# Two-layer trunk: delta-rule branch, top-k attention branch, gates, feed-forward

A Trainium2 kernel in Tile, and a series of changes to it. Each change is traced through the code, then its result is given.

Each layer projects the gained activations X with weights that are split into a high and a low float32r part, accumulating in PSUM through `dense` and `tokproj`. The eight PSUM banks are divided among three pools, called here by their tags: "acc" with three slots, "g" with two and "x" with three, each tile filling one bank. TensorE does the projections and most transposes, ScalarE and VectorE move the results to SBUF and do the elementwise work, and GpSimd forms the powers and some masked products. `gdn` runs the delta-rule recurrence chunk by chunk, carrying the state in two alternating 512-column parts of the upper half of `gt10`. Tile orders everything by the reads and writes of each tile and by the slots of each tag.

## The inputs

The reference program's inputs, by name, type and shape:

~~~text
x: float32 [1, 512, 1024]
meta_tokens: float32 [16, 1024]
norm_mix: float32 [2, 1024]
w_in: float32 [2, 1024, 3408]
conv_a: float32 [2, 4, 1536]
a_log: float32 [2, 4]
dt_bias: float32 [2, 4]
a_out_norm: float32 [2, 128]
q_norm: float32 [2, 128]
k_norm: float32 [2, 128]
kidx_norm: float32 [2, 64]
w_branch_a: float32 [2, 512, 1024]
w_branch_b: float32 [2, 512, 1024]
w_gate: float32 [2, 1024, 2048]
b_gate: float32 [2, 2048]
w_out: float32 [2, 1024, 1024]
norm_ffn: float32 [2, 1024]
w_up: float32 [2, 1024, 5632]
conv_ffn: float32 [2, 3, 2816]
w_down: float32 [2, 2816, 1024]
~~~

## The kernel

This version passes the check below. Parts that the changes do not touch are left out, as marked.

~~~python
import math
from contextlib import ExitStack
import numpy as np
import concourse.bacc as bacc
import concourse.bass as bass
import concourse.tile as tile
from concourse import mybir
from concourse.bass_utils import run_bass_kernel_spmd
F32 = mybir.dt.float32
F32R = mybir.dt.float32r
AF = mybir.ActivationFunctionType
ALU = mybir.AluOpType
PSUM = bass.MemoryType.PSUM
DRAM = bass.MemoryType.DRAM
L, D, T, NM, SEQ = 2, 1024, 528, 16, 512
KT = D // 128
FF = 2816
FT = FF // 128
EPS = 1e-6
BIG = 1e30
WC = 4
NACC, NG = 3, 2
SEL = -3e38
INV = -2e38
V_CONVA, V_CONVF, V_BG, V_AON = 0, 48, 114, 130
V_QN, V_KN, V_KI, V_ALOG, V_DT, V_END = 131, 259, 387, 451, 455, 459
C_ID = 0
C_ONE = 128
C_TRI = 256
C_MK = C_TRI + 192
C_LM = C_MK + 128
C_I64 = C_LM + 384
C_M0 = C_I64 + 64
C_PW = C_M0 + 144
C_END = C_PW + 16
E_CA, E_SA, E_CI, E_SI = 0, 320, 640, 800
E_TRI = 960
E_TOT = E_TRI + 384
E_SEL = E_TOT + 384
E_END = E_SEL + 384
def _rope(dim):
    e = (np.arange(0, dim, 2, dtype=np.float32) / np.float32(dim)).astype(np.float64)
    inv = np.float32(1) / np.power(10000.0, e).astype(np.float32)
    ang = (np.arange(T, dtype=np.float32)[:, None] * inv[None, :]).astype(np.float64)
    return np.cos(ang).astype(np.float32), np.sin(ang).astype(np.float32)
def _tok(t):
    out = np.zeros((128, 5) + t.shape[1:], np.float32)
    out[:, 0] = t[:128]
    for i in range(4):
        out[:, i + 1] = t[NM + 128 * i:NM + 128 * i + 128]
    return out
def _consts():
    c = np.zeros((128, C_END), np.float32)
# ... lines 54 to 81 left out
    c[:, C_PW:C_PW + 16] = -0.5
    return c, e
def trunk(tc, a, dbg=None):
    nc = tc.nc
    es = ExitStack()
    with es:
        _trunk(es, tc, nc, a, dbg or (lambda *x: None))
def _trunk(es, tc, nc, a, dump):
    pool = lambda n, b, **k: es.enter_context(tc.tile_pool(name=n, bufs=b, **k))
    p1 = pool("p1", 1)
    pw = pool("pw", 2)
    p2 = pool("p2", 2)
    acc_p = pool("acc", NACC, space=PSUM)
    g_p = pool("gp", NG, space=PSUM)
    x_p = pool("xp", 8 - NACC - NG, space=PSUM)
    dr = pool("dr", 1, space=DRAM)
    V, S, G, PE = nc.vector, nc.scalar, nc.gpsimd, nc.tensor
    mul, add, sub, mx, mn = ALU.mult, ALU.add, ALU.subtract, ALU.max, ALU.min
    def sm(shape, name="sm", tag="x"):
        t = {"x": x_p, "g": g_p, "acc": acc_p}[tag].tile([128, 512], F32, tag=tag, name=name)
        n = int(np.prod(shape[1:]))
        v = t[:shape[0], :n]
        if len(shape) == 2:
            return v
        names = "abcd"[:len(shape) - 1]
        return v.rearrange("p (%s) -> p %s" % (" ".join(names), " ".join(names)),
                           **{k: s for k, s in zip(names, shape[1:])})
    def acc():
        return [acc_p.tile([128, 512], F32, tag="acc", name="acc") for _ in range(2)]
    cst = p1.tile([128, C_END], F32, name="cst")
    gains = p1.tile([128, 16 * L], F32, name="gains")
    hsrc = [a["h0"][:, k, :] for k in range(KT)]
    ident = cst[:, C_ID:C_ID + 128]
    ones = cst[:, C_ONE:C_ONE + 128]
    mneg = cst[:, C_PW:C_PW + 16]
    def cc(o, n):
        return cst[:, o:o + n]
    vecs = []
    def load_vec(l):
        v = p1.tile([128, V_END], F32, tag="vec", name=f"vec{l}")
        nc.scalar.dma_start(v, a["vec"][l])
        vecs.append(v)
    class Norm:
        def __init__(self, l, which):
            self.off = 16 * l + 8 * which
            self.x = []
            self.sq = p1.tile([128, T], F32, tag="sqacc", name="sqacc")
        def feed(self, k, hk, t0=0):
            g = gains[:, self.off + k:self.off + k + 1]
            x = p1.tile([128, 2, T], F32R, tag=f"X{k}", name=f"X{k}")
            S.activation(x[:, 0, t0:], hk[:, t0:], AF.Copy, scale=g)
            V.scalar_tensor_tensor(x[:, 1, t0:], hk[:, t0:], g, x[:, 0, t0:].bitcast(F32), op0=mul, op1=sub)
            self.x.append(x)
            if k == 0:
                S.activation(self.sq[:, t0:], hk[:, t0:], AF.Square)
            else:
                t = p2.tile([128, T], F32, tag="th", name="sqt", bufs=2)
                S.activation(t[:, t0:], hk[:, t0:], AF.Square)
                V.tensor_tensor(self.sq[:, t0:], self.sq[:, t0:], t[:, t0:], op=add)
        def stats(self, t0=0, tag="x"):
            ps = sm([128, 5], "nps", tag)
            st = p1.tile([128, 5], F32, tag="st", name="st", bufs=2)
            if t0:
                V.memset(self.sq[:, :t0], 1.0)
            for i in range(5):
                o = 0 if i == 0 else NM + 128 * (i - 1)
                PE.matmul(ps[:, i:i + 1], self.sq[:, o:o + 128], ones[:, :1], start=True, stop=True)
            ms = p1.tile([128, 5], F32, tag="ms", name="ms", bufs=2)
            V.tensor_scalar(ms, ps, 1.0 / D, EPS, op0=mul, op1=add)
            G.tensor_tensor(st, ms, mneg[:, :5], op=ALU.pow)
            rb = p1.tile([128, T], F32, tag="rb", name="rb")
            b0, b1 = sm([128, 400], "rbp", tag), sm([128, 128], "rbp", tag)
            for i in range(5):
                n = NM if i == 0 else 128
                o = b1 if i == 4 else b0[:, 0 if i == 0 else NM + 128 * (i - 1):][:, :n]
                PE.matmul(o, st[:, i:i + 1].to_broadcast([128, 128]), ident[:, :n], start=True, stop=True)
            S.activation(rb[:, :400], b0, AF.Copy)
            S.activation(rb[:, 400:], b1, AF.Copy)
            self.st, self.rb = st, rb
    def weights(src, n):
        w = pw.tile([128, WC * 128], F32, tag="wst", name="wst", bufs=3)
        nc.sync.dma_start(w[:, :n], src)
        h = pw.tile([128, WC * 128], F32R, tag="wh", name="wh")
        lo = pw.tile([128, WC * 128], F32R, tag="wl", name="wl")
        S.activation(h[:, :n], w[:, :n], AF.Copy)
        V.tensor_tensor(lo[:, :n], w[:, :n], h[:, :n].bitcast(F32), op=sub)
        return h, lo
    def dense(src, kts, rhs, t0, n):
        ps = acc()
        for k0 in range(0, kts, WC):
            kn = min(WC, kts - k0)
            h, lo = weights(src[:, k0 * 128:(k0 + kn) * 128], kn * 128)
            for j in range(2):
                for k in range(kn):
                    kk = k0 + k
                    ws = slice(k * 128, k * 128 + 128)
                    for w, part in ((h, 0), (h, 1), (lo, 0)):
                        x = rhs(kk, part)
                        PE.matmul(ps[j][:, :n], w[:, ws], x[:, t0 + j * n:t0 + (j + 1) * n],
                                  start=(kk == 0 and w is h and part == 0), stop=(kk == kts - 1 and w is lo))
        return [(ps[j][:, :n], slice(t0 + j * n, t0 + (j + 1) * n)) for j in range(2)]
    def bc(ap, shape):
        return ap.to_broadcast(shape)
    def layer(l, nm):
        nonlocal hsrc
        vec = vecs[l]
        last = l == L - 1
        t0, hn = (12, 258) if last else (0, 264)
        X = nm.x
        def vc(o, n=1):
            return vec[:, o:o + n]
        Q = lambda i, shape, dt=F32, name=None: p1.tile(shape, dt, tag=f"Q{i}", name=name or f"Q{i}")
        def tokproj(src, cols, tts, banks):
            for kk in range(KT):
                h, lo = weights(src[:, kk * cols:(kk + 1) * cols], cols)
                for k in range(1):
                    for w, part in ((h, 0), (h, 1), (lo, 0)):
                        for tt, b in zip(tts, banks):
                            o = 0 if tt == 0 else NM + 128 * (tt - 1)
                            PE.matmul(b, X[kk][:, part, o:o + 128], w[:, k * cols:(k + 1) * cols],
                                      start=(kk == 0 and w is h and part == 0), stop=(kk == KT - 1 and w is lo))
        banks = lambda n, m, name: [sm([128, n], f"{name}{i}", "g" if i < NG else "x") for i in range(m)]
        mb = banks(336, 5, "misc")
        tokproj(a["w_misc"][l], 336, range(5), mb)
        nm.stats(0, "acc")
        st, rb = nm.st, nm.rb
        dump(f"st{l}", st)
        kq = [Q(i, [128, 8, 4, 64], name=f"kq{i}") for i in range(2)]
        va = Q(2, [128, 2, 8, 2, 64], name="va")
        kq0 = p1.tile([128, 2, 4, 64], F32, tag="kq0", name="kq0")
        va0 = p1.tile([128, 2, 2, 64], F32, tag="va0", name="va0")
# ... lines 213 to 215 left out
        def aproj(h):
            hh, hp = h // 2, h % 2
            for kind in range(4):
                ps = dense(a["w_a"][l, 4 * kind + h], KT, lambda k, part: X[k][:, part], 0, 264)
                cs = p2.tile([128, T + 3], F32, tag="cs", name="cs", bufs=2)
                th = p2.tile([128, T], F32, tag="th", name="th", bufs=2)
# ... lines 222 to 225 left out
                if kind < 3:
                    cv = p2.tile([128, T], F32, tag="cv", name="cv", bufs=2)
                    cw = V_CONVA + 4 * (4 * kind + h)
                    S.activation(cv, cs[:, 0:T], AF.Copy, scale=vc(cw))
                    for i in range(1, 4):
                        V.scalar_tensor_tensor(cv, cs[:, i:i + T], vc(cw + i), cv, op0=mul, op1=add)
                else:
                    cv = cs[:, 3:3 + T]
                S.activation(th, cv, AF.Tanh, scale=0.5)
# ... lines 235 to 255 left out
        vt = p1.tile([128, 5, 128], F32, tag="vt", name="vt")
        kT = p1.tile([128, T], F32, tag="kT", name="kT")
        ikT = p1.tile([128, SEQ], F32, tag="ikT", name="ikT")
        iwt = p1.tile([128, 5, 8], F32, tag="iwt", name="iwt")
        ab = p1.tile([128, 5, 8], F32, tag="ab", name="ab")
        ss = p1.tile([128, 5, 2], F32, tag="kss", name="kss")
        mis = Q(8, [128, 5, 208], name="mis")
        ms_t = []
        for tt in range(5):
# ... lines 265 to 271 left out
            jk = p2.tile([128, 128], F32, tag="junk", name="junk", bufs=2)
            S.activation(jk[:, :64], m[:, :64], AF.Square, accum_out=ss[:, tt, 0:1])
            S.activation(jk[:, :128], m[:, 80:208], AF.Square, accum_out=ss[:, tt, 1:2])
        V.tensor_scalar(ss[:, :, 0], ss[:, :, 0], 1.0 / 64, EPS, op0=mul, op1=add)
        V.tensor_scalar(ss[:, :, 1], ss[:, :, 1], 1.0 / 128, EPS, op0=mul, op1=add)
        kr = p1.tile([128, 5, 2], F32, tag="kr", name="kr")
        G.tensor_tensor(kr, ss, mneg[:, :10].rearrange("p (a b) -> p a b", a=5), op=ALU.pow)
        for tt in range(5):
# ... lines 280 to 282 left out
            V.scalar_tensor_tensor(kx, m[:, 80:208], kr[:, tt, 1:2], vc(V_KN, 128), op0=mul, op1=mul)
            h2 = lambda o, n: et[:, o:o + n].rearrange("p (a b) -> p a b", a=2)
            r1, r2 = h2(e0 + 128, 128), h2(e0 + 256, 128)
            kx2 = kx.rearrange("p (a b) -> p a b", a=2)
            V.tensor_tensor(r1, kx2, bc(ca[:, tt][:, None, :], [128, 2, 64]), op=mul)
            V.tensor_tensor(r2, kx2, bc(sa[:, tt][:, None, :], [128, 2, 64]), op=mul)
            ko = h2(e0 + 384, 128)
            V.tensor_tensor(ko[:, 0], r1[:, 0], r2[:, 1], op=sub)
            V.tensor_tensor(ko[:, 1], r1[:, 1], r2[:, 0], op=add)
            pt = sm([128, 128], "kTp", "acc")
            PE.transpose(pt, et[:, e0 + 384:e0 + 512], ident)
            if tt == 0:
                S.activation(kT[:, :NM], pt[:, :NM], AF.Copy)
            else:
                S.activation(kT[:, NM + 128 * (tt - 1):NM + 128 * tt], pt, AF.Copy)
            if tt == 0:
                continue
# ... lines 300 to 302 left out
            q1, q2 = h2(e0 + 576, 64), h2(e0 + 640, 64)
            V.tensor_tensor(q1, ix2, bc(ci[:, tt][:, None, :], [128, 2, 32]), op=mul)
            V.tensor_tensor(q2, ix2, bc(si[:, tt][:, None, :], [128, 2, 32]), op=mul)
            io = et[:, e0 + 704:e0 + 832].rearrange("p (a b c) -> p a b c", a=2, b=2)
            V.tensor_tensor(io[:, :, 0], bc(q1[:, 0][:, None, :], [128, 2, 32]), bc(q2[:, 1][:, None, :], [128, 2, 32]), op=sub)
            V.tensor_tensor(io[:, :, 1], bc(q1[:, 1][:, None, :], [128, 2, 32]), bc(q2[:, 0][:, None, :], [128, 2, 32]), op=add)
            pt = sm([128, 128], "ikTp", "acc")
            PE.transpose(pt, et[:, e0 + 704:e0 + 832], ident)
            S.activation(ikT[:, 128 * (tt - 1):128 * tt], pt, AF.Copy)
        dump(f"kT{l}", kT)
        dump(f"ikT{l}", ikT)
        dump(f"vt{l}", vt)
        ib = banks(512, 3, "iq")
        tokproj(a["w_iq"][l], 512, (2, 3, 4), ib)
        rq = Q(7, [128, 2, 2, 512], name="rq")
        rq_n = [0]
        def rope_heads(ps, nh, hd, tcs, tss, name):
            r1, r2 = rq[:, rq_n[0] % 2, 0], rq[:, rq_n[0] % 2, 1]
            rq_n[0] += 1
            f = lambda t: t.rearrange("p (h a d) -> p h a d", h=nh, a=2)
            x, y1, y2 = f(ps), f(r1), f(r2)
            for u in range(2):
                V.tensor_tensor(y1[:, :, u], x[:, :, u], bc(tcs[u][:, None, :], [128, nh, hd]), op=mul)
                V.tensor_tensor(y2[:, :, u], x[:, :, 1 - u], bc(tss[u][:, None, :], [128, nh, hd]), op=mul)
            V.tensor_tensor(y1[:, :, 0], y1[:, :, 0], y2[:, :, 0], op=sub)
            V.tensor_tensor(y1[:, :, 1], y1[:, :, 1], y2[:, :, 1], op=add)
            return r1
        iqTt = Q(5, [128, 3, 4, 128], name="iqT")
        iqT = [iqTt[:, i] for i in range(3)]
        for i in range(1, 4):
            tt = i + 1
            r = rope_heads(ib[i - 1], 8, 32, (ci[:, tt], ci[:, tt]), (si[:, tt], si[:, tt]), "iq")
            pt = sm([128, 4, 128], "iqTp", "acc")
            for j in range(4):
                PE.transpose(pt[:, j], r[:, 128 * j:128 * j + 128], ident)
            S.activation(iqT[i - 1], pt, AF.Copy)
        dump(f"iqT{l}", iqT[0])
        aproj(1)
        tts = range(5)
        qb = banks(512, 5, "bq")
        tokproj(a["w_bq"][l], 512, tts, [qb[tt] for tt in tts])
        bqT = Q(6, [128, 4, 512], name="bqT")
        qs = p1.tile([128, 5, 4], F32, tag="qs", name="qs")
        qss = p1.tile([128, 5, 4], F32, tag="qss", name="qss")
        mq = None
        for tt in tts:
            s = st[:, tt:tt + 1]
            jk = p2.tile([128, 128], F32, tag="junk", name="junk", bufs=2)
            for h in range(4):
                S.activation(jk[:, :128], qb[tt][:, 128 * h:128 * h + 128], AF.Square, scale=s,
                             accum_out=qss[:, tt, h:h + 1])
            V.tensor_scalar(qss[:, tt], qss[:, tt], 1.0 / 128, EPS, op0=mul, op1=add)
            G.tensor_tensor(qs[:, tt], qss[:, tt], mneg[:, :4], op=ALU.pow)
            V.tensor_scalar(qs[:, tt], qs[:, tt], s, 128 ** -0.5, op0=mul, op1=mul)
            r = rope_heads(qb[tt], 4, 64, (tcq[:, tt, :64], tcq[:, tt, 64:]), (tsq[:, tt, :64], tsq[:, tt, 64:]), "bq")
            if tt == 0:
                V.tensor_tensor(r.rearrange("p (h d) -> p h d", h=4), r.rearrange("p (h d) -> p h d", h=4),
                                bc(qs[:, 0, :, None], [128, 4, 128]), op=mul)
            pt = sm([128, 4, 128], "bqTp", "acc")
            for j in range(4):
                PE.transpose(pt[:, j], r[:, 128 * j:128 * j + 128], ident)
            if tt == 0:
                mq = p1.tile([128, 4, NM], F32, tag="mq", name="mq")
                S.activation(mq, pt[:, :, :NM], AF.Copy)
            else:
                S.activation(bqT[:, tt - 1].rearrange("p (h t) -> p h t", h=4), pt, AF.Copy)
        dump(f"bqT{l}", bqT)
        dump(f"qs{l}", qs)
        aproj(2)
        aproj(3)
        x = p1.tile([128, 5, 4], F32, tag="sx", name="sx")
        ax = p1.tile([128, 5, 4], F32, tag="sax", name="sax")
        u = p1.tile([128, 5, 4], F32, tag="su", name="su")
        w = p1.tile([128, 5, 4], F32, tag="sw", name="sw")
        lw = p1.tile([128, 5, 4], F32, tag="slw", name="slw")
        gt = p1.tile([128, 5, 4], F32, tag="sg", name="sg")
        be = p1.tile([128, 5, 4], F32, tag="sbe", name="sbe")
        V.tensor_tensor(x, ab[:, :, 0:4], bc(vc(V_DT, 4)[:, None, :], [128, 5, 4]), op=add)
        V.scalar_tensor_tensor(ax, x, -1.0, x, op0=mul, op1=mx)
        S.activation(u, ax, AF.Exp, scale=-1.0)
# ... lines 383 to 390 left out
        ea = p1.tile([128, 4], F32, tag="sea", name="sea")
# ... lines 392 to 403 left out
        dk = p1.tile([128, 3, 9, 2], F32, tag="dk", name="dk")
# ... lines 405 to 411 left out
        egl = p1.tile([128, 9, 4], F32, tag="egl", name="egl")
# ... lines 413 to 415 left out
        ekt = p1.tile([128, 9, 2], F32, tag="ekt", name="ekt")
        V.tensor_tensor(ekt, dk[:, 1], dk[:, 0], op=sub)
        V.tensor_scalar(ekt, ekt, 0.0, None, op0=mn)
        S.activation(ekt, ekt, AF.Exp)
        oA = za
        gt8 = [Q(i, [128, 2048], name=f"gt{i}") for i in (8, 4)]
        gt9 = Q(9, [128, 2048], name="gt9")
        gt10 = Q(10, [128, 2048], name="gt10")
        grp = [0]
        aon = p1.tile([128, 1], F32, tag="aon", name="aon")
        V.tensor_scalar(aon, vc(V_AON), 0.5, None, op0=mul)
        state = [None]
        def gdn(tok, tt, chunks, levels):
            g = len(chunks)
            c0 = chunks[0]
            n = NM if tt == 0 else 64 * g
            gi = grp[0]
            grp[0] += 1
            def part(t, o, names, **k):
                m = int(np.prod(list(k.values())))
                return t[:, o:o + m].rearrange("p (%s) -> p %s" % (names, names), **k)
            kqc = lambda c, hp: kq0[:, hp] if tt == 0 else kq[hp][:, c0 - 1 + c]
            vac = lambda c, hp: va0[:, hp] if tt == 0 else va[:, hp, c0 - 1 + c]
            flat = lambda t: t.rearrange("p a b -> p (a b)")
            ssq = p2.tile([128, 2, g, 2], F32, tag="ssq", name="ssq")
            def tokens(src, name):
                t = sm([128, g, 2, 128], name, "g")
                for c in range(g):
                    for hp in range(2):
                        PE.transpose(t[:, c, hp], flat(src(c, hp)), ident)
                return t
            def sumsq(t, u):
                for c in range(g):
                    for hp in range(2):
                        jk = p2.tile([128, 128], F32, tag="junk", name="junk", bufs=2)
                        S.activation(jk, t[:, c, hp], AF.Square, accum_out=ssq[:, u, c, hp:hp + 1])
            tk = tokens(lambda c, hp: kqc(c, hp)[:, 0:2], "tk")
            sumsq(tk, 0)
            kt_ = part(gt8[gi % 2], 1024, "a b c", a=g, b=2, c=128)
            V.tensor_tensor(kt_, tk, bc(ekt[:, c0:c0 + g, :, None], [128, g, 2, 128]), op=mul)
            tq = tokens(lambda c, hp: kqc(c, hp)[:, 2:4], "tq")
            sumsq(tq, 1)
            V.tensor_scalar(ssq, ssq, 0.25, EPS, op0=mul, op1=add)
            rr = p2.tile([128, 2, g, 2], F32, tag="rr", name="rr")
            G.tensor_tensor(rr, ssq, mneg[:, :4 * g].rearrange("p (a b c) -> p a b c", a=2, b=g), op=ALU.pow)
            rk, rq = rr[:, 0], rr[:, 1]
            sk = p2.tile([128, g, 2], F32, tag="sk", name="sk")
            V.tensor_tensor(sk, ssq[:, 0], rk, op=mul)
            bp = p2.tile([128, g, 2], F32, tag="bp", name="bp")
            V.scalar_tensor_tensor(bp, rk, 0.25, rk, op0=mul, op1=mul)
            V.tensor_tensor(bp, bp, bet[:, c0:c0 + g], op=mul)
            tv = tokens(vac, "tv")
            vv = part(gt8[gi % 2], 1536, "a b c", a=g, b=2, c=128)
            V.tensor_tensor(vv, tv, bc(sk[:, :, :, None], [128, g, 2, 128]), op=mul)
            R = part(gt9, 0, "a b c d", a=g, b=2, c=2, d=64)
            for c in range(g):
                tri = cc(C_TRI + 64 * (0 if tt == 0 else c + 1), 64)
                G.tensor_tensor(R[:, c], bc(tri[:, None, None, :], [128, 2, 2, 64]),
                                bc(gt[:, tt].rearrange("p (b a) -> p a b", a=2)[:, :, :, None], [128, 2, 2, 64]), op=mul)
            gb = sm([128, g, 2, 2, 64], "gb", "g")
            PE.matmul(gb, ones, R, start=True, stop=True)
            eg = part(gt9, 512, "a b c d", a=g, b=2, c=2, d=64)
            S.activation(eg, gb, AF.Exp)
            ks = part(gt8[gi % 2], 0, "a b c d", a=g, b=2, c=4, d=64)
            for hp in range(2):
                x = kq0[:, hp:hp + 1] if tt == 0 else kq[hp][:, c0 - 1:c0 - 1 + g]
                V.tensor_tensor(ks[:, :, hp, 0::3], x[:, :, 0:2], eg[:, :, hp], op=mul)
                V.tensor_tensor(ks[:, :, hp, 1], x[:, :, 3], eg[:, :, hp, 0], op=mul)
                V.tensor_tensor(ks[:, :, hp, 2], x[:, :, 2], eg[:, :, hp, 1], op=mul)
            pk = sm([128, g, 2, 2, 64], "kkqk", "g")
            for c in range(g):
                for hp in range(2):
                    for hh in range(2):
                        x = kqc(c, hp)
                        PE.matmul(pk[64 * hh:64 * hh + 64, c, hp], x[:, hh], x[:, 0::3] if hh == 0 else x[:, 1:3],
                                  start=True, stop=True)
            E = part(gt10, 512 * (gi % 2), "a b c d", a=2, b=g, c=2, d=64)
            d = E[:, 1]
            for hh in range(2):
                r = slice(64 * hh, 64 * hh + 64)
                V.tensor_tensor(d[r], gb[r, :, :, hh], bc(gc[r, c0:c0 + g, :, None], [64, g, 2, 64]), op=sub)
            V.tensor_scalar(E[:, 0], d, -1.0, 0.0, op0=mul, op1=mn)
            V.tensor_scalar(d, d, 0.0, None, op0=mn)
            S.activation(E, E, AF.Exp)
            e3 = E.rearrange("p k c h s -> p k (c h) s")
            V.tensor_tensor(e3, e3, bc(cc(C_MK, 128).rearrange("p (k s) -> p k s", k=2)[:, :, None, :], [128, 2, 2 * g, 64]), op=mul)
            V.tensor_tensor(e3, e3, pk.rearrange("p c h k s -> p k (c h) s"), op=mul)
            M = part(gt9, 1536 + 256 * (gi % 2), "a b", a=2 * g, b=64)
            bpf = bp.rearrange("p c h -> p (c h)")
            V.tensor_tensor(M, e3[:, 0], bc(bpf[:, :, None], [128, 2 * g, 64]), op=mul)
            lm = lambda i: bc(cc(C_LM + 64 * i, 64)[:, None, :], [128, 2 * g, 64])
            Tm = p2.tile([128, 2 * g, 64], F32, tag="T", name="T", bufs=2)
            G.tensor_tensor(Tm, M, lm(0), op=mul)
            V.tensor_tensor(Tm, bc(cc(C_I64, 64)[:, None, :], [128, 2 * g, 64]), Tm, op=sub)
            U = p2.tile([128, 2 * g, 64], F32, tag="U", name="U", bufs=2)
            V.transpose(U, Tm)
            for lv in range(1, levels + 1):
                Ml = p2.tile([128, 2 * g, 64], F32, tag="Ml", name="Ml", bufs=2)
                G.tensor_tensor(Ml, M, lm(lv), op=mul)
                p = sm([128, 2 * g, 64], "vps", "g")
                for ch in range(2 * g):
                    for hh in range(2):
                        r = slice(64 * hh, 64 * hh + 64)
                        PE.matmul(p[r, ch], Ml[r, ch], U[r, ch], start=True, stop=True)
                W = p2.tile([128, 2 * g, 64], F32, tag="W", name="W", bufs=2)
                S.activation(W, p, AF.Copy)
                p = sm([128, 2 * g, 64], "tps", "g")
                fin = lv == levels
                for ch in range(2 * g):
                    for hh in range(2):
                        r = slice(64 * hh, 64 * hh + 64)
                        if fin:
                            PE.matmul(p[r, ch], Tm[r, ch], W[r, ch], start=True, stop=True)
                        else:
                            PE.matmul(p[r, ch], W[r, ch], Tm[r, ch], start=True, stop=True)
                if fin:
                    V.tensor_tensor(U, U, p, op=sub)
                else:
                    V.tensor_tensor(Tm, Tm, p, op=sub)
                    V.transpose(U, Tm)
            ub = p2.tile([128, g, 2, 64], F32, tag="ub", name="ub", bufs=2)
            V.tensor_tensor(ub.rearrange("p c h s -> p (c h) s"), U, bc(bpf[:, :, None], [128, 2 * g, 64]), op=mul)
            osb = part(gt9, 1024, "a b c", a=g, b=2, c=128)
            for c in range(g):
                s0 = state[0]
                pa = sm([128, 4, 128], "scan")
                if s0 is not None:
                    for h in range(4):
                        hh, hp = h // 2, h % 2
                        PE.matmul(pa[:, h], flat(ks[:, c, hp, 2 * hh:2 * hh + 2]), s0[:, h], start=(h == 0), stop=False, skip_group_check=True)
                    r_ = p2.tile([128, 2, 128], F32, tag="r", name="r", bufs=1)
                    for hh in range(2):
                        r = slice(64 * hh, 64 * hh + 64)
                        V.tensor_tensor(r_[r], vv[r, c], pa[r, 2 * hh:2 * hh + 2], op=sub)
                else:
                    r_ = vv[:, c]
                py = sm([128, 2, 128], "y")
                for hp in range(2):
                    for hh in range(2):
                        r = slice(64 * hh, 64 * hh + 64)
                        PE.matmul(py[r, hp], ub[r, c, hp], r_[r, hp], start=True, stop=True)
                y = p2.tile([128, 2, 128], F32, tag="y", name="y", bufs=1)
                S.activation(y, py, AF.Copy)
                for hp in range(2):
                    for hh in range(2):
                        r = slice(64 * hh, 64 * hh + 64)
                        o = slice(64 - 64 * hh, 128 - 64 * hh)
                        PE.matmul(pa[o, 2 * hh + hp], E[r, 1, c, hp], y[r, hp],
                                  start=(s0 is None and hp == 0), stop=True, skip_group_check=True)
                if c0 + c < 8:
                    s1 = part(gt10, 1024 + 512 * ((c0 + c) % 2), "a b", a=4, b=128)
                    for hh in range(2):
                        r = slice(64 * hh, 64 * hh + 64)
                        pd = sm([128, 2, 128], "dS")
                        for hp in range(2):
                            PE.matmul(pd[:, hp], kt_[r, c, hp], y[r, hp], start=True, stop=True)
                        for hp in range(2):
                            h = 2 * hh + hp
                            if s0 is None:
                                V.tensor_copy(s1[:, h], pd[:, hp])
                            else:
                                V.scalar_tensor_tensor(s1[:, h], s0[:, h], egl[:, c0 + c, h:h + 1], pd[:, hp], op0=mul, op1=add)
                    state[0] = s1
                for hh in range(2):
                    o = slice(64 - 64 * hh, 128 - 64 * hh)
                    S.activation(osb[o, c], pa[o, 2 * hh:2 * hh + 2], AF.Copy)
            oss = p2.tile([128, g, 2], F32, tag="oss", name="oss")
            for c in range(g):
                for hp in range(2):
                    jk = p2.tile([128, 128], F32, tag="junk", name="junk", bufs=2)
                    S.activation(jk[:, :128], osb[:, c, hp], AF.Square, accum_out=oss[:, c, hp:hp + 1])
            fq = p2.tile([128, g, 2], F32, tag="fq", name="fq")
            V.tensor_scalar(fq, rq, 0.5 * 128 ** -0.5, None, op0=mul)
# ... lines 589 to 591 left out
            fo = p2.tile([128, g, 2], F32, tag="fo", name="fo")
            G.tensor_tensor(fo, oss, mneg[:, :2 * g].rearrange("p (a b) -> p a b", a=g), op=ALU.pow)
            V.tensor_tensor(fo, fo, fq, op=mul)
            V.tensor_tensor(osb, osb, bc(fo[:, :, :, None], [128, g, 2, 128]), op=mul)
            po = sm([128, g, 2, 2, 64], "oT", "g")
            for c in range(g):
                for hp in range(2):
# ... lines 599 to 610 left out
        for i in range(1, 4):
            n = 128 * (i + 1)
            mk = p1.tile([128, NM + n], F32, tag=f"mk{i}", name=f"mk{i}")
            sc = mk[:, NM:]
            for h in range(8):
# ... lines 616 to 618 left out
                rl = p2.tile([128, 512], F32, tag="PT", name="rl", bufs=3)
# ... lines 620 to 628 left out
            for r in range(16):
                m8 = p2.tile([128, 8], F32, tag="m8", name="m8", bufs=2)
# ... lines 631 to 637 left out
        nb = p1.tile([64, 4], F32, tag="mnb", name="mnb")
        V.tensor_reduce(nb[:, 0:1], ps, axis=mybir.AxisListType.X, op=mx, negate=True)
        pm = p1.tile([64, NM], F32, tag="mp", name="mp")
# ... lines 641 to 645 left out
        pts = p1.tile([NM, 64], F32, tag="mpTs", name="mpTs")
# ... lines 647 to 650 left out
        for i in range(4):
            n = NM + 128 * (i + 1)
            Pt = Q(7, [128, 4, T], name="Pt")
            mxs = p2.tile([128, 2, 4], F32, tag="mxs", name="mxs")
            nb = p2.tile([128, 4], F32, tag="nb", name="nb")
            sums = p2.tile([128, 4], F32, tag="sums", name="sums")
# ... lines 657 to 673 left out
            for j in range(i + 2):
# ... lines 675 to 678 left out
                pts = p2.tile([128, 4, 128], F32, tag="PT", name="PT", bufs=3)
# ... lines 680 to 686 left out
        hb = p1.tile([128, 16], F32, tag="hb", name="hb")
        V.tensor_scalar(hb, vc(V_BG, 16), 0.5, None, op0=mul)
        tg = []
        for m in range(16):
            ps = dense(a["w_gate"][l, m], KT, lambda k, part: X[k][:, part], t0, hn)
            gu = p2.tile([128, T], F32, tag="cv", name="gu", bufs=2)
            for p, t in ps:
                V.tensor_tensor(gu[:, t], p, rb[:, t], op=mul)
            gg = p2.tile([128, T], F32, tag="th", name="gg", bufs=2)
            S.activation(gg[:, t0:], gu[:, t0:], AF.Tanh, scale=0.5, bias=hb[:, m:m + 1])
            t = dr.tile([128, T], F32, name=f"tg{l}_{m}")
            nc.gpsimd.dma_start(t[:, t0:], gg[:, t0:])
            tg.append(t)
        def split(o, q0, name):
            hl = [Q(q0 + i, [128, 4, T], F32R, name=name + "hl"[i]) for i in range(2)]
            for h in range(4):
                S.activation(hl[0][:, h, t0:], o[:, h, t0:], AF.Copy)
                V.tensor_tensor(hl[1][:, h, t0:], o[:, h, t0:], hl[0][:, h, t0:].bitcast(F32), op=sub)
            return hl
        def reload(t, tag):
            s = p2.tile([128, T], F32, tag=tag, name=tag, bufs=2 if tag == "gl" else 1)
            nc.gpsimd.dma_start(s[:, t0:], t[:, t0:])
            return s
        yb = []
        oBs = split(oB, 6, "oB")
        for m in range(8):
            g = reload(tg[8 + m], "gl")
            ps = dense(a["w_br_b"][l, m], 4, lambda k, part: oBs[part][:, k], t0, hn)
            y = p2.tile([128, T], F32, tag="cv", name="yb", bufs=2)
            for p, t in ps:
                V.scalar_tensor_tensor(y[:, t], g[:, t], 1.0, p, op0=add, op1=mul)
            t = dr.tile([128, T], F32, name=f"yb{l}_{m}")
            nc.gpsimd.dma_start(t[:, t0:], y[:, t0:])
            yb.append(t)
        Y = []
        oAs = split(oA, 0, "oA")
        for m in range(8):
# ... lines 724 to 726 left out
            y = p2.tile([128, T], F32, tag="cv", name="ya", bufs=2)
# ... lines 728 to 738 left out
        for m in range(8):
            hk = p2.tile([128, T], F32, tag="hk", name="hk", bufs=2)
# ... lines 741 to 744 left out
            t = dr.tile([128, T], F32, name=f"h{l}_{m}")
# ... lines 746 to 750 left out
    def ffn(l, nf, h1, t0, hn):
        vec = vecs[l]
        last = l == L - 1
        X = nf.x
        Yf = []
        for j in range(FT):
            if j % 2 == 0:
                yt = p1.tile([128, 2, 2, T], F32R, tag=f"Q{j // 2}", name=f"F{j // 2}")
# ... lines 759 to 763 left out
            cs = p2.tile([128, T + 3], F32, tag="cs", name="cs", bufs=2)
# ... lines 765 to 767 left out
            cv = p2.tile([128, T], F32, tag="cv", name="cv", bufs=2)
# ... lines 769 to 772 left out
            th = p2.tile([128, T], F32, tag="th", name="th", bufs=2)
# ... lines 774 to 776 left out
            uu = p2.tile([128, T], F32, tag="gl", name="uu", bufs=2)
# ... lines 778 to 785 left out
        for m in range(8):
            hk = p2.tile([128, T], F32, tag="hk", name="hk", bufs=2)
# ... lines 788 to 793 left out
            else:
                t = dr.tile([128, T], F32, name=f"g{l}_{m}")
# ... lines 796 to 804 left out
    for k in range(KT):
        hk = p2.tile([128, T], F32, tag="hk", name="hk", bufs=2)
# ... lines 807 to 818 left out
    def ptok(w):
        return w.reshape(L, KT, 128, -1).transpose(0, 2, 1, 3).reshape(L, 128, -1)
    def pfeat(w):
        k, c = w.shape[1], w.shape[2]
        return w.reshape(L, k // 128, 128, c // 128, 128).transpose(0, 3, 2, 1, 4).reshape(L, c // 128, 128, k)
# ... lines 824 to 848 left out
def kernel(**inputs):
    arrays = pack(inputs)
    nc = bacc.Bacc("TRN2", target_bir_lowering=False, num_devices=1)
    a = {k: nc.dram_tensor(k, v.shape, F32, kind="ExternalInput").ap() for k, v in arrays.items()}
    a["out"] = nc.dram_tensor("out", (128, KT, SEQ), F32, kind="ExternalOutput").ap()
    with tile.TileContext(nc) as tc:
        trunk(tc, a)
    r = run_bass_kernel_spmd(nc, [arrays], core_ids=[0])
    o = np.asarray(r.results[0]["out"])
    return np.ascontiguousarray(o.transpose(2, 1, 0).reshape(1, SEQ, D))
~~~

## The check

Each version is built for the chip and then run in the instruction-level simulator with its race detector on. The run must end, and the outputs must be finite and agree with the reference within bounds. A version can fail by a data race (a PSUM bank conflict among them), a semaphore race, a deadlock, NaN or inf, wrong values, a read of memory that it has not written, or a refusal by the build. The simulator fills memory that was never written with NaN and refuses most reads of bytes that still belong to an earlier tile. Tile gives a tile its slot at its first write; tiles of one tag take their slots in the order in which the code first writes them, while other ready work may be reordered; a deadlock over slots is found when the kernel is built.

## Change 1, to the kernel above

~~~diff
--- before.py
+++ after.py
@@ -289,7 +289,7 @@
             ko = h2(e0 + 384, 128)
             V.tensor_tensor(ko[:, 0], r1[:, 0], r2[:, 1], op=sub)
             V.tensor_tensor(ko[:, 1], r1[:, 1], r2[:, 0], op=add)
-            pt = sm([128, 128], "kTp", "acc")
+            pt = sm([128, 128], "kTp")
             PE.transpose(pt, et[:, e0 + 384:e0 + 512], ident)
             if tt == 0:
                 S.activation(kT[:, :NM], pt[:, :NM], AF.Copy)
@@ -306,7 +306,7 @@
             io = et[:, e0 + 704:e0 + 832].rearrange("p (a b c) -> p a b c", a=2, b=2)
             V.tensor_tensor(io[:, :, 0], bc(q1[:, 0][:, None, :], [128, 2, 32]), bc(q2[:, 1][:, None, :], [128, 2, 32]), op=sub)
             V.tensor_tensor(io[:, :, 1], bc(q1[:, 1][:, None, :], [128, 2, 32]), bc(q2[:, 0][:, None, :], [128, 2, 32]), op=add)
-            pt = sm([128, 128], "ikTp", "acc")
+            pt = sm([128, 128], "ikTp")
             PE.transpose(pt, et[:, e0 + 704:e0 + 832], ident)
             S.activation(ikT[:, 128 * (tt - 1):128 * tt], pt, AF.Copy)
         dump(f"kT{l}", kT)
@@ -332,7 +332,7 @@
         for i in range(1, 4):
             tt = i + 1
             r = rope_heads(ib[i - 1], 8, 32, (ci[:, tt], ci[:, tt]), (si[:, tt], si[:, tt]), "iq")
-            pt = sm([128, 4, 128], "iqTp", "acc")
+            pt = sm([128, 4, 128], "iqTp")
             for j in range(4):
                 PE.transpose(pt[:, j], r[:, 128 * j:128 * j + 128], ident)
             S.activation(iqT[i - 1], pt, AF.Copy)
@@ -358,7 +358,7 @@
             if tt == 0:
                 V.tensor_tensor(r.rearrange("p (h d) -> p h d", h=4), r.rearrange("p (h d) -> p h d", h=4),
                                 bc(qs[:, 0, :, None], [128, 4, 128]), op=mul)
-            pt = sm([128, 4, 128], "bqTp", "acc")
+            pt = sm([128, 4, 128], "bqTp")
             for j in range(4):
                 PE.transpose(pt[:, j], r[:, 128 * j:128 * j + 128], ident)
             if tt == 0:
~~~

The change moves the PSUM tiles of the kTp, ikTp, iqTp and bqTp transposes from the three-slot "acc" pool to the three-slot "x" pool. Two things are to be checked: whether the "x" tiles of mb are released without waiting on any kTp transpose, and whether the first bqTp can get an "x" slot while qb[2] to qb[4] are held and rope_heads alternates between two halves of rq.

`mb` puts its tiles 2, 3 and 4 in the three "x" slots. The first `for tt in range(5):` loop squares `m` into `ss`, `kr` follows, and the second loop writes kTp from `et`; the copy into `kT` then reads it. The data runs from `m` through `kr` to kTp and not back. The lines that read `mb` are left out; whatever they do, the second place decides.

`qb = banks(512, 5, "bq")` puts qb[2], qb[3] and qb[4] in all three "x" slots, and `tokproj` writes them before any bqTp. Three iq calls leave `rq_n[0]` at 3, so the five bq calls of `rope_heads` use halves 1, 0, 1, 0, 1 of `rq`.

The first bqTp's transposes read half 1 and need an "x" slot. qb[2] goes free only after its `rope_heads`, which overwrites half 1 and so waits for those transposes. qb[3] overwrites half 0, read by the second bqTp's transposes; qb[4] overwrites half 1, read by the third's. Both of those tiles take slots after the first. Three slots are held, and each release waits on the first bqTp.

Verdict: it deadlocks.

Result: the version deadlocked.

~~~text
DeadlockException: Deadlock detected!
Tile kq0_11102 (needed by I-11104, InstMemset from kernel.py::213) is waiting for a slot of tag 'kq0' (without tag= or offset=, a tile's tag is its name) of pool 'p1' (bufs=1); all of that tag's slots are held by kq0_340.
Tile vec1_10904 (needed by I-10905, InstDMACopy from kernel.py::122) is waiting for a slot of tag 'vec' of pool 'p1' (bufs=1); all of that tag's slots are held by vec0_79.
Tile hk_5872 (needed by I-5873, InstDMACopy from kernel.py::741) is waiting for a slot of tag 'hk' (without tag= or offset=, a tile's tag is its name) of pool 'p2' (bufs=2); all of that tag's slots are held by hk_5726, hk_5798.
Tile gt9_2136 (needed by I-2168, InstTensorTensor from kernel.py::473) is waiting for a slot of tag 'Q9' of pool 'p1' (bufs=1); all of that tag's slots are held by early_638.
[cut]
~~~

## Change 2, to the kernel above

~~~diff
--- before.py
+++ after.py
@@ -538,7 +538,7 @@
             osb = part(gt9, 1024, "a b c", a=g, b=2, c=128)
             for c in range(g):
                 s0 = state[0]
-                pa = sm([128, 4, 128], "scan")
+                pa = sm([128, 4, 128], "scan", "g")
                 if s0 is not None:
                     for h in range(4):
                         hh, hp = h // 2, h % 2
@@ -549,7 +549,7 @@
                         V.tensor_tensor(r_[r], vv[r, c], pa[r, 2 * hh:2 * hh + 2], op=sub)
                 else:
                     r_ = vv[:, c]
-                py = sm([128, 2, 128], "y")
+                py = sm([128, 2, 128], "y", "g")
                 for hp in range(2):
                     for hh in range(2):
                         r = slice(64 * hh, 64 * hh + 64)
@@ -566,7 +566,7 @@
                     s1 = part(gt10, 1024 + 512 * ((c0 + c) % 2), "a b", a=4, b=128)
                     for hh in range(2):
                         r = slice(64 * hh, 64 * hh + 64)
-                        pd = sm([128, 2, 128], "dS")
+                        pd = sm([128, 2, 128], "dS", "g")
                         for hp in range(2):
                             PE.matmul(pd[:, hp], kt_[r, c, hp], y[r, hp], start=True, stop=True)
                         for hp in range(2):
~~~

The change takes the PSUM tiles pa, py and pd of the chunk loop in gdn from the "g" pool, which has two slots, instead of "x". Two things are to be checked: whether py and both pd tiles can each get a "g" slot while pa stays live until its copy into osb, and whether the "g" tiles written before and after the loop are released without waiting on a later one.

With `s0` set, a pass first writes pa, py, pd, pd, the pd tiles only where `c0 + c < 8`. pa keeps one slot until `S.activation(osb[o, c], pa[o, 2 * hh:2 * hh + 2], AF.Copy)`. py's one reader, `S.activation(y, py, AF.Copy)`, stands before the first pd, and each pd is read into `s1` before the next, so the second slot serves them in turn. With `s0` None the order is py, pa, pd, pd, and py is copied to `y` before pa starts. The next chunk's tiles come after all these readers. So two slots suffice.

Before the loop, tk is read by its squares and `kt_` before tq starts, tq by its squares before tv, and tv by `vv` before gb. gb and pk are live together, exactly two, and `d` and `e3` read them before the first vps. Each vps is copied to `W` before its tps, and each tps is subtracted before the next vps or the loop. po is local to `gdn`, first written after the last osb copy, and the next call's tk follows it; its readers are among the lines left out, which the change does not touch. Every other release rests on code that stands before the tile that needs the slot.

Verdict: it passes the check.

Result: the version passed the check.

## Change 3, to the kernel above

~~~diff
--- before.py
+++ after.py
@@ -200,10 +200,10 @@
                             o = 0 if tt == 0 else NM + 128 * (tt - 1)
                             PE.matmul(b, X[kk][:, part, o:o + 128], w[:, k * cols:(k + 1) * cols],
                                       start=(kk == 0 and w is h and part == 0), stop=(kk == KT - 1 and w is lo))
-        banks = lambda n, m, name: [sm([128, n], f"{name}{i}", "g" if i < NG else "x") for i in range(m)]
+        banks = lambda n, m, name: [sm([128, n], f"{name}{i}", "g" if i < 3 else "x") for i in range(m)]
         mb = banks(336, 5, "misc")
         tokproj(a["w_misc"][l], 336, range(5), mb)
-        nm.stats(0, "acc")
+        nm.stats()
         st, rb = nm.st, nm.rb
         dump(f"st{l}", st)
         kq = [Q(i, [128, 8, 4, 64], name=f"kq{i}") for i in range(2)]
@@ -289,7 +289,7 @@
             ko = h2(e0 + 384, 128)
             V.tensor_tensor(ko[:, 0], r1[:, 0], r2[:, 1], op=sub)
             V.tensor_tensor(ko[:, 1], r1[:, 1], r2[:, 0], op=add)
-            pt = sm([128, 128], "kTp", "acc")
+            pt = sm([128, 128], "kTp")
             PE.transpose(pt, et[:, e0 + 384:e0 + 512], ident)
             if tt == 0:
                 S.activation(kT[:, :NM], pt[:, :NM], AF.Copy)
@@ -306,7 +306,7 @@
             io = et[:, e0 + 704:e0 + 832].rearrange("p (a b c) -> p a b c", a=2, b=2)
             V.tensor_tensor(io[:, :, 0], bc(q1[:, 0][:, None, :], [128, 2, 32]), bc(q2[:, 1][:, None, :], [128, 2, 32]), op=sub)
             V.tensor_tensor(io[:, :, 1], bc(q1[:, 1][:, None, :], [128, 2, 32]), bc(q2[:, 0][:, None, :], [128, 2, 32]), op=add)
-            pt = sm([128, 128], "ikTp", "acc")
+            pt = sm([128, 128], "ikTp")
             PE.transpose(pt, et[:, e0 + 704:e0 + 832], ident)
             S.activation(ikT[:, 128 * (tt - 1):128 * tt], pt, AF.Copy)
         dump(f"kT{l}", kT)
~~~

The change makes banks take its first three tiles from "g" instead of the first NG, and moves the stats, kTp and ikTp tiles from "acc" to "x". Two things are to be checked: whether the tiles of nm.stats() can get "x" slots beside those mb holds, and whether tokproj can accumulate into three "g" tiles at once with the slots g_p has and the buffers of weights.

With `i < 3`, mb[3] and mb[4] take two of the three "x" slots, so one is open for `nm.stats()`. There ps is read by `V.tensor_scalar(ms, ps, 1.0 / D, EPS, op0=mul, op1=add)`; b0 is read by `S.activation(rb[:, :400], b0, AF.Copy)`, which needs only the matmuls of `i` 0 to 3; b1 follows. One slot can serve the three in turn, so this place holds.

mb[0], mb[1] and mb[2] share tag "g", and `g_p` has NG = 2 slots. At `kk` 0 `tokproj` writes mb[0] and mb[1], which take both, and then mb[2]. A bank's sum is complete only at `kk` 7, so neither slot is freed before that.

`weights` takes "wh" and "wl" from `pw` with two buffers each. The `h` of `kk` 0 is also read by mb[2]'s matmul, so its buffer stays held. mb[0] and mb[1] can advance through `kk` 1, but `kk` 2 needs that buffer. The buffer waits for mb[2], mb[2] waits for a "g" slot, the slot waits for `kk` 7, and `kk` 7 waits for `kk` 2.

Verdict: it deadlocks.

Result: the version deadlocked.

~~~text
DeadlockException: Deadlock detected!
Tile cs_557 (needed by I-559, InstMemset from kernel.py::223) is waiting for a slot of tag 'cs' (without tag= or offset=, a tile's tag is its name) of pool 'p2' (bufs=2); all of that tag's slots are held by cs_407, cs_482.
Tile kq0_11102 (needed by I-11104, InstMemset from kernel.py::213) is waiting for a slot of tag 'kq0' (without tag= or offset=, a tile's tag is its name) of pool 'p1' (bufs=1); all of that tag's slots are held by kq0_340.
Tile va0_11103 (needed by I-11105, InstMemset from kernel.py::214) is waiting for a slot of tag 'va0' (without tag= or offset=, a tile's tag is its name) of pool 'p1' (bufs=1); all of that tag's slots are held by va0_341.
[cut]
~~~

## Change 4, to the kernel above

~~~diff
--- before.py
+++ after.py
@@ -358,7 +358,7 @@
             if tt == 0:
                 V.tensor_tensor(r.rearrange("p (h d) -> p h d", h=4), r.rearrange("p (h d) -> p h d", h=4),
                                 bc(qs[:, 0, :, None], [128, 4, 128]), op=mul)
-            pt = sm([128, 4, 128], "bqTp", "acc")
+            pt = sm([128, 4, 128], "bqTp")
             for j in range(4):
                 PE.transpose(pt[:, j], r[:, 128 * j:128 * j + 128], ident)
             if tt == 0:
@@ -437,24 +437,23 @@
             kqc = lambda c, hp: kq0[:, hp] if tt == 0 else kq[hp][:, c0 - 1 + c]
             vac = lambda c, hp: va0[:, hp] if tt == 0 else va[:, hp, c0 - 1 + c]
             flat = lambda t: t.rearrange("p a b -> p (a b)")
+            pk = sm([128, g, 2, 2, 64], "kkqk", "g")
+            for c in range(g):
+                for hp in range(2):
+                    for hh in range(2):
+                        x = kqc(c, hp)
+                        PE.matmul(pk[64 * hh:64 * hh + 64, c, hp], x[:, hh], x[:, 0::3] if hh == 0 else x[:, 1:3],
+                                  start=True, stop=True)
+            tk, tv, tq = (sm([128, g, 2, 128], nme, "g") for nme in ("tk", "tv", "tq"))
             ssq = p2.tile([128, 2, g, 2], F32, tag="ssq", name="ssq")
-            def tokens(src, name):
-                t = sm([128, g, 2, 128], name, "g")
-                for c in range(g):
-                    for hp in range(2):
-                        PE.transpose(t[:, c, hp], flat(src(c, hp)), ident)
-                return t
-            def sumsq(t, u):
-                for c in range(g):
-                    for hp in range(2):
-                        jk = p2.tile([128, 128], F32, tag="junk", name="junk", bufs=2)
-                        S.activation(jk, t[:, c, hp], AF.Square, accum_out=ssq[:, u, c, hp:hp + 1])
-            tk = tokens(lambda c, hp: kqc(c, hp)[:, 0:2], "tk")
-            sumsq(tk, 0)
-            kt_ = part(gt8[gi % 2], 1024, "a b c", a=g, b=2, c=128)
-            V.tensor_tensor(kt_, tk, bc(ekt[:, c0:c0 + g, :, None], [128, g, 2, 128]), op=mul)
-            tq = tokens(lambda c, hp: kqc(c, hp)[:, 2:4], "tq")
-            sumsq(tq, 1)
+            for c in range(g):
+                for hp in range(2):
+                    PE.transpose(tk[:, c, hp], flat(kqc(c, hp)[:, 0:2]), ident)
+                    PE.transpose(tv[:, c, hp], flat(vac(c, hp)), ident)
+                    PE.transpose(tq[:, c, hp], flat(kqc(c, hp)[:, 2:4]), ident)
+                    jk = p2.tile([128, 128], F32, tag="junk", name="junk", bufs=2)
+                    S.activation(jk[:, :128], tk[:, c, hp], AF.Square, accum_out=ssq[:, 0, c, hp:hp + 1])
+                    S.activation(jk[:, :128], tq[:, c, hp], AF.Square, accum_out=ssq[:, 1, c, hp:hp + 1])
             V.tensor_scalar(ssq, ssq, 0.25, EPS, op0=mul, op1=add)
             rr = p2.tile([128, 2, g, 2], F32, tag="rr", name="rr")
             G.tensor_tensor(rr, ssq, mneg[:, :4 * g].rearrange("p (a b c) -> p a b c", a=2, b=g), op=ALU.pow)
@@ -464,7 +463,8 @@
             bp = p2.tile([128, g, 2], F32, tag="bp", name="bp")
             V.scalar_tensor_tensor(bp, rk, 0.25, rk, op0=mul, op1=mul)
             V.tensor_tensor(bp, bp, bet[:, c0:c0 + g], op=mul)
-            tv = tokens(vac, "tv")
+            kt_ = part(gt8[gi % 2], 1024, "a b c", a=g, b=2, c=128)
+            V.tensor_tensor(kt_, tk, bc(ekt[:, c0:c0 + g, :, None], [128, g, 2, 128]), op=mul)
             vv = part(gt8[gi % 2], 1536, "a b c", a=g, b=2, c=128)
             V.tensor_tensor(vv, tv, bc(sk[:, :, :, None], [128, g, 2, 128]), op=mul)
             R = part(gt9, 0, "a b c d", a=g, b=2, c=2, d=64)
@@ -482,13 +482,6 @@
                 V.tensor_tensor(ks[:, :, hp, 0::3], x[:, :, 0:2], eg[:, :, hp], op=mul)
                 V.tensor_tensor(ks[:, :, hp, 1], x[:, :, 3], eg[:, :, hp, 0], op=mul)
                 V.tensor_tensor(ks[:, :, hp, 2], x[:, :, 2], eg[:, :, hp, 1], op=mul)
-            pk = sm([128, g, 2, 2, 64], "kkqk", "g")
-            for c in range(g):
-                for hp in range(2):
-                    for hh in range(2):
-                        x = kqc(c, hp)
-                        PE.matmul(pk[64 * hh:64 * hh + 64, c, hp], x[:, hh], x[:, 0::3] if hh == 0 else x[:, 1:3],
-                                  start=True, stop=True)
             E = part(gt10, 512 * (gi % 2), "a b c d", a=2, b=g, c=2, d=64)
             d = E[:, 1]
             for hh in range(2):
~~~

The change moves bqTp from "acc" to "x", and in gdn puts the pk matmuls first and merges the tk, tv and tq transposes and square sums into one loop. Two things are to be checked: whether the first bqTp can get an "x" slot while qb[2] to qb[4] are held and rq is reused, and whether two "g" slots can serve pk, tk, tv, tq and gb.

`qb` holds its first two tiles in "g" and qb[2], qb[3], qb[4] in the three "x" slots. `rope_heads` was called three times for iq, so tt 0 to 4 write halves 1, 0, 1, 0, 1 of `rq`. The transposes of tt 0 read half 1 and write the first bqTp, which now needs an "x" slot.

qb[2] is released by its `rope_heads`, which overwrites half 1 and must wait for those transposes. qb[3] overwrites half 0 and waits for the second bqTp's transposes; qb[4] waits for the third's. Both of these are first written after the first bqTp. All three holders therefore wait on the tile that waits for them.

`gdn` holds a second fault. pk keeps one of two "g" slots until `e3`, which needs gb. tk, tv and tq must share the other, yet tv's reader `vv` needs `sk`, then `rr`, then the squares of tq, which is written after tv. The bqTp circle is met first.

Verdict: it deadlocks.

Result: the version deadlocked.

~~~text
DeadlockException: Deadlock detected!
Tile kq0_11084 (needed by I-11086, InstMemset from kernel.py::213) is waiting for a slot of tag 'kq0' (without tag= or offset=, a tile's tag is its name) of pool 'p1' (bufs=1); all of that tag's slots are held by kq0_340.
Tile va0_11085 (needed by I-11087, InstMemset from kernel.py::214) is waiting for a slot of tag 'va0' (without tag= or offset=, a tile's tag is its name) of pool 'p1' (bufs=1); all of that tag's slots are held by va0_341.
Tile vec1_10886 (needed by I-10887, InstDMACopy from kernel.py::122) is waiting for a slot of tag 'vec' of pool 'p1' (bufs=1); all of that tag's slots are held by vec0_79.
[cut]
~~~
